# A change to a kernel

A Trainium2 kernel in Tile. Each change is traced through the code before it is run; then its result is given, and at the end why.

## The inputs

From the reference program:

~~~python
D_MODEL = 1024
BATCH = 1
SEQ = 256
DEPTH = 2
DEC_BATCH = 1
DEC_SEQ = 512
PAST_LEN = 128
HEAD_DIM = 64
GRID_W = 64
NA_HEADS = 8
NA_WIN_ROWS = 8
NA_WIN_COLS = 16
NA_QCOLS = 16
NA_KCOLS = 32
GQA_Q_HEADS = 8
GQA_KV_HEADS = 2
AXIAL_THETA = 10000.0
DIFF_HEADS = 8
D_FF = 4 * D_MODEL
ROPE_THETA = 10000.0
Q_BLOCK = 128
NORM_EPS = 1e-6
QK_NORM_EPS = 1e-6
SUBLN_EPS = 1e-5
A_WIDTH = NA_HEADS * HEAD_DIM
B_Q_WIDTH = GQA_Q_HEADS * HEAD_DIM
B_KV_WIDTH = GQA_KV_HEADS * HEAD_DIM
EVEN_IN = 3 * A_WIDTH + B_Q_WIDTH + 2 * B_KV_WIDTH
EVEN_OUT = A_WIDTH + B_Q_WIDTH
EVEN_SPLITS = [A_WIDTH, 2 * A_WIDTH, 3 * A_WIDTH, 3 * A_WIDTH + B_Q_WIDTH,
               3 * A_WIDTH + B_Q_WIDTH + B_KV_WIDTH]
DIFF_WIDTH = 2 * DIFF_HEADS * HEAD_DIM
ODD_IN = 3 * DIFF_WIDTH
ODD_SPLITS = [DIFF_WIDTH, 2 * DIFF_WIDTH]
N_EVEN = (DEPTH + 1) // 2
N_ODD = DEPTH // 2
kernel_name = "hybrid_natten_gqa_diffattn_encoder"
_drawn_inputs = setup_inputs
def setup_inputs(seed: int = 0) -> dict:
    key = jax.random.key(seed)
    ks = jax.random.split(key, 24)
    f32 = jnp.float32
    def normal(k, shape, scale):
        return jax.random.normal(k, shape, dtype=f32) * scale
    def gain(k, shape):
        return 1.0 + 0.02 * jax.random.normal(k, shape, dtype=f32)
    return {
        "x_prompt": normal(ks[0], (BATCH, SEQ, D_MODEL), 1.0),
        "x_sample": normal(ks[1], (DEC_BATCH, DEC_SEQ, D_MODEL), 1.0),
        "ln_mix_e": gain(ks[2], (N_EVEN, D_MODEL)),
        "w_in_e": normal(ks[3], (N_EVEN, D_MODEL, EVEN_IN), D_MODEL ** -0.5),
        "rpb": normal(ks[4], (N_EVEN, NA_HEADS, 2 * NA_WIN_ROWS - 1, 2 * NA_WIN_COLS - 1), 0.02),
        "q_norm_b": gain(ks[5], (N_EVEN, HEAD_DIM)),
        "k_norm_b": gain(ks[6], (N_EVEN, HEAD_DIM)),
        "w_out_e": normal(ks[7], (N_EVEN, EVEN_OUT, D_MODEL), EVEN_OUT ** -0.5),
        "ln_mix_o": gain(ks[8], (N_ODD, D_MODEL)),
        "w_in_o": normal(ks[9], (N_ODD, D_MODEL, ODD_IN), D_MODEL ** -0.5),
        "lambda_q1": normal(ks[10], (N_ODD, HEAD_DIM), 0.1),
        "lambda_k1": normal(ks[11], (N_ODD, HEAD_DIM), 0.1),
        "lambda_q2": normal(ks[12], (N_ODD, HEAD_DIM), 0.1),
        "lambda_k2": normal(ks[13], (N_ODD, HEAD_DIM), 0.1),
        "subln_g": gain(ks[14], (N_ODD, 2 * HEAD_DIM)),
        "w_out_o": normal(ks[15], (N_ODD, DIFF_WIDTH, D_MODEL), DIFF_WIDTH ** -0.5),
        "ln_mlp": gain(ks[16], (DEPTH, D_MODEL)),
        "w_up": normal(ks[17], (DEPTH, D_MODEL, D_FF), D_MODEL ** -0.5),
        "w_down": normal(ks[18], (DEPTH, D_FF, D_MODEL), D_FF ** -0.5),
        "ln_f": gain(ks[19], (D_MODEL,)),
    }
def setup_inputs(seed=0):
    import zlib
    import numpy as np
    out = dict(_drawn_inputs(seed))
    spreads = {}
    factors = {'ln_mix_e': 8.0,
     'rpb': 8.0,
     'q_norm_b': 8.0,
     'k_norm_b': 8.0,
     'ln_mix_o': 5.414,
     'lambda_q1': 200.0,
     'subln_g': 134.715,
     'ln_f': 22.993,
     'lambda_q2': 64.0,
     'lambda_k2': 30.24,
     'ln_mlp': 3.363}
    for name, (base, spread) in spreads.items():
        noise = np.random.default_rng([zlib.crc32(name.encode()), seed]).standard_normal(out[name].shape)
        drawn = base * np.exp(spread * noise) if base else spread * noise
        out[name] = jnp.asarray(drawn.astype(out[name].dtype))
    for name, factor in factors.items():
        out[name] = (out[name] * factor).astype(out[name].dtype)
    return out
~~~

## The kernel

This version passes the check below. Parts that the changes do not touch are left out, as marked.

~~~python
import math
from contextlib import ExitStack
import numpy as np
import concourse.bass as bass
import concourse.tile as tile
from concourse import mybir
from concourse.masks import make_identity
from concourse._compat import with_exitstack
F32 = mybir.dt.float32
F32R = mybir.dt.float32r
AF = mybir.ActivationFunctionType
ALU = mybir.AluOpType
AX = mybir.AxisListType
P = 128
D = 1024
KD = D // P
TS = 512
TP = 256
NT = TS + TP
TT = NT // P
HD = 64
FF = 4 * D
NG = 4
GF = FF // P // NG
SJ = 3
PLAN = ((2, 0), (3, 1), (2, 0), (3, 1), (1, 0), (3, 1), (2, 0))
HT = NT // 2
MO = (0, 4, 1, 5, 2, 6, 3, 7)
MASKED = -3.0e38
LAM_INIT = 0.8 - 0.6 * math.exp(-0.3)
BANKS = {"mm": 3, "at": 5}
SEGS = ((0, TS), (TS, NT))
@with_exitstack
def kernel_body(ctx: ExitStack, tc: tile.TileContext, a: dict, y: bass.AP):
    nc = tc.nc
    cpool = ctx.enter_context(tc.tile_pool(name="cpool", bufs=1))
    wpool = ctx.enter_context(tc.tile_pool(name="wpool", bufs=1))
    xpool = ctx.enter_context(tc.tile_pool(name="xpool", bufs=1))
    spool = ctx.enter_context(tc.tile_pool(name="spool", bufs=8))
    psum = ctx.enter_context(tc.tile_pool(name="psum", bufs=4, space=bass.MemoryType.PSUM))
    dram = ctx.enter_context(tc.tile_pool(name="dram", bufs=1, space=bass.MemoryType.DRAM))
    ident = cpool.tile([P, P], F32, name="ident")
    make_identity(nc, ident)
    ones = cpool.tile([P, 8], F32, name="ones")
    nc.vector.memset(ones, 1.0)
    nhalf = cpool.tile([P, 8], F32, name="nhalf")
    nc.scalar.activation(nhalf, ones, AF.Copy, scale=-0.5)
    ones = ones[:, :2]
    gains = cpool.tile([P, 7, KD], F32, name="gains")
# ... lines 50 to 52 left out
    def ps_tile(tag, name):
        return psum.tile([P, 512], F32, tag=tag, name=name, bufs=BANKS[tag])
    woff = {}
    def wload(src, width, pieces=1):
        off = woff.get(src, 0)
        woff[src] = off + P * width
        raw = wpool.tile([P, 1024], F32, tag="wraw", name="wraw", bufs=3)[:, :width]
        view = a[src][off : off + P * width].rearrange("(p w) -> p w", w=width)
        w = width // pieces
        return raw, [lambda s=slice(i * w, (i + 1) * w): nc.sync.dma_start(raw[:, s], view[:, s]) for i in range(pieces)]
    def wsplit(hi, lo, raw, dve=False):
        if dve:
            nc.vector.tensor_copy(hi, raw)
        else:
            nc.scalar.activation(hi, raw, AF.Copy)
        nc.vector.tensor_tensor(out=lo, in0=raw, in1=hi.bitcast(F32), op=ALU.subtract)
    def whilo(width):
        return (wpool.tile([P, 1024], F32R, tag="whi", name="whi", bufs=4)[:, :width],
                wpool.tile([P, 1024], F32R, tag="wlo", name="wlo", bufs=4)[:, :width])
    def wtile(src, width):
        raw, loads = wload(src, width)
        loads[0]()
        hi, lo = whilo(width)
        wsplit(hi, lo, raw)
        return hi, lo
    def wcol(tiles):
        def col(k, part, c0, w):
            b = (k % 4) * 256 + c0
            return tiles[k // 4][part][:, b : b + w]
        return col
    def wgroup(src):
        return wcol([wtile(src, 1024) for _ in range(2)])
    def split(src, name, gain=None):
        hi = hl[0].tile([P, NT], F32R, tag="xh", name=f"{name}h", bufs=8)
        lo = hl[0].tile([P, NT], F32R, tag="xl", name=f"{name}l", bufs=8)
        halve(hi, lo, src, gain)
        return hi, lo
    def halve(hi, lo, src, gain=None):
        if gain is None:
            nc.scalar.activation(hi, src, AF.Copy)
            nc.vector.tensor_tensor(out=lo, in0=src, in1=hi.bitcast(F32), op=ALU.subtract)
        else:
            nc.scalar.activation(hi, src, AF.Copy, scale=gain)
            nc.vector.scalar_tensor_tensor(out=lo, in0=src, scalar=gain, in1=hi.bitcast(F32), op0=ALU.mult, op1=ALU.subtract)
    hl = [None]
    def open_hl():
        es = ExitStack()
        hl[0] = es.enter_context(tc.tile_pool(name="xhl", bufs=8, side="right", reuse_waits="tile"))
        return es
    def gcol(g, k):
        return gains[:, g, k : k + 1]
    class Norm:
        def __init__(self, temp, seg=(0, NT), acc=None):
            self.temp, self.seg, self.n = temp, slice(*seg), 0
            self.tiles = range(seg[0] // P, seg[1] // P)
            self.acc = cpool.tile([P, NT], F32, tag="acc", name="acc", bufs=1) if acc is None else acc
            self.parts = [self.acc]
# ... lines 110 to 122 left out
        def rstd(self):
            n = len(self.tiles)
            ss = ps_tile("at", "ss")
            for i, t in enumerate(self.tiles):
                for j, part in enumerate(self.parts):
                    nc.tensor.matmul(ss[:, 2 * i : 2 * i + 2], part[:, t * P : (t + 1) * P], ones,
                                     start=j == 0, stop=j == len(self.parts) - 1)
            ms = spool.tile([P, TT], F32, tag="ms", name="ms", bufs=2)[:, :n]
            nc.vector.tensor_scalar(ms, ss[:, 0 : 2 * n : 2], 1.0 / D, 1e-6, op0=ALU.mult, op1=ALU.add)
            rt = cpool.tile([P, TT], F32, tag="rt", name="rt", bufs=2)[:, :n]
            nc.gpsimd.tensor_tensor(out=rt, in0=ms, in1=nhalf[:, :n], op=ALU.pow)
            return rt
        def spread(self, rt, R=None):
            if R is None:
                R = cpool.tile([P, NT], F32, tag="R", name="R", bufs=1)
            for s, e in SEGS:
                ts_ = [t for t in self.tiles if s <= t * P < e]
                if not ts_:
                    continue
                pb = ps_tile("at", "pb")
                for t in ts_:
                    i = self.tiles.index(t)
# ... lines 145 to 148 left out
    def proj_tok(col, xs, t, ps):
        tk = slice(t * P, (t + 1) * P)
        for k in range(KD):
            xh, xl = xs[k]
            for i, (st, part) in enumerate(((xh, 0), (xh, 1), (xl, 0))):
                nc.tensor.matmul(ps[:, :256], st[:, tk], col(k, part, 0, 256),
                                 start=(k == 0 and i == 0), stop=(k == KD - 1 and i == 2))
            if k % 2 == 1:
                yield
    def proj_feat(lhs, xs, nk, pa, pb):
        for k in range(nk):
            xh, xl = xs[k]
            for i, (part, mv) in enumerate(((0, xh), (0, xl), (1, xh))):
                w = lhs(k, part)
                for ps, (s, e) in ((pa, SEGS[0]), (pb, SEGS[1])):
                    nc.tensor.matmul(ps[:, : e - s], w, mv[:, s:e],
                                     start=(k == 0 and i == 0), stop=(k == nk - 1 and i == 2))
            yield
    def run(gen):
        for _ in gen:
            pass
    class Chain:
        def __init__(self, gens):
            self.it = (None for g in gens for _ in g())
            self.n = 0
            self.due = []
        def later(self, steps, fn):
            self.due.append((self.n + steps, fn))
            self.due.sort(key=lambda d: d[0])
        def pull(self, to):
            while self.n < to:
                if next(self.it, self) is self:
                    break
                self.n += 1
                while self.due and self.due[0][0] <= self.n:
                    self.due.pop(0)[1]()
        def drain(self):
            self.pull(1 << 30)
            for _, fn in self.due:
                fn()
            self.due = []
    def attention(units, chain, targets):
        live = []
        n = len(targets) - 1
        for i in range(n):
            a, b = targets[i], targets[i + 1]
            chain.pull(a)
            live.append(units[i]())
            live[-1][0]()
            chain.pull(a + (b - a) // 2)
            if i > 1:
                live.pop(0)[3]()
            if i:
                live[-2][2]()
            chain.pull(b)
            live[-1][1]()
        live[0][3]()
        live[1][2]()
        live[1][3]()
    def evac_halves(pa, pb, fn):
        fn(pa[:, :TS], slice(0, TS))
        fn(pb[:, :TP], slice(TS, NT))
    def scores(name, n, q, k, qs, ks):
        out = [ps_tile("at", name)[:, :n] for _ in range(2)]
        for i, (a_, b_) in enumerate(((0, 0), (0, 1), (1, 0))):
            for h in range(2):
                hp = slice(h * HD, (h + 1) * HD)
                nc.tensor.matmul(out[h], q(a_, hp, qs), k(b_, hp, ks), start=i == 0, stop=i == 2)
        return out
    flip = [0]
    def transposed(pool, blocks, tag, name):
        n = len(blocks)
        pt = ps_tile("at", f"{name}_ps")
        for i, b in enumerate(blocks):
            nc.tensor.transpose(out=pt[:, i * P : (i + 1) * P], in_=b, identity=ident)
        sb = pool.tile([P, 512], F32, tag=tag, name=name)
        flip[0] ^= 1
        if flip[0]:
            nc.vector.tensor_copy(sb[:, : n * P], pt[:, : n * P])
        else:
            nc.scalar.activation(sb[:, : n * P], pt[:, : n * P], AF.Copy)
        return sb
    def o_out(o_tok, o_tile, t, gain=1.0):
        pt = ps_tile("at", "otp")[:, :P]
        nc.tensor.transpose(out=pt, in_=o_tok, identity=ident)
        nc.scalar.activation(o_tile[:, t * P : (t + 1) * P], pt, AF.Copy, scale=gain)
    def ramp(marks):
        r = [int(round(m0 + (m1 - m0) * i / TT)) for m0, m1 in zip(marks, marks[1:]) for i in range(TT)]
        return r + [marks[-1]]
    def xo_tile(name):
        return xpool.tile([P, NT], F32, tag="xo", name=name, bufs=9)
    def even_attention():
        es = ExitStack()
        ap = es.enter_context(tc.tile_pool(name="eattn", bufs=2))
        xs, loads = [], []
        nm = Norm(lambda: ap.tile([P, NT], F32, tag="v", name="sq", bufs=3))
        raws, x0s = [], []
        for i in range(2):
            raw, ld = wload("w_in_e", 1024, 4)
            raws.append(raw)
            for j in range(4):
                k = 4 * i + j
                x0 = xo_tile("x0")
                x0s.append(x0)
                loads.append(lambda x0=x0, k=k: nc.sync.dma_start(x0, a["xT"][:, k, :]))
                loads.append(ld[j])
        for ld in loads:
# ... lines 256 to 267 left out
        qkg = ap.tile([P, 4, HD], F32, tag="qkg", name="qkg", bufs=1)
        nc.scalar.dma_start(qkg, a["qkg"])
        rts, tabs = [], []
        def tables():
            rts.append(nm.rstd())
            for i, sc in ((0, HD ** -0.5), (1, 1.0)):
                tb = ropeE if i else xo_tile("tabq").rearrange("p (a t d) -> p a t d", a=2, d=HD)
                for j in range(2):
                    nc.vector.scalar_tensor_tensor(
                        out=tb[:, j], in0=ropeE[:, j], scalar=sc,
                        in1=qkg[:, 2 * i + j, None, :].broadcast_to([P, TT, HD]), op0=ALU.mult, op1=ALU.mult)
                tabs.append(tb)
        def norm_rope(ps, nh, t, tab, dst):
# ... lines 281 to 285 left out
            ss = spool.tile([P, 4], F32, tag="ss", name="ss")[:, :nh]
            nc.vector.tensor_reduce(out=ss, in_=t0.rearrange("p (h d) -> p h d", d=HD), axis=AX.X, op=ALU.add)
            nc.vector.tensor_scalar(ss, ss, 1.0 / HD, 1e-6, op0=ALU.mult, op1=ALU.add)
            rn = spool.tile([P, 4], F32, tag="rn", name="rn")[:, :nh]
            nc.gpsimd.tensor_tensor(out=rn, in0=ss, in1=nhalf[:, :nh], op=ALU.pow)
            nc.gpsimd.tensor_tensor(out=rn, in0=rn, in1=r.broadcast_to([P, nh]), op=ALU.mult)
            nc.vector.tensor_tensor(out=t1.rearrange("p (h d) -> p h d", d=HD), in0=ps.rearrange("p (h d) -> p h d", d=HD),
# ... lines 293 to 301 left out
            def scale():
                for h in range(nh):
                    c = slice(h * HD, (h + 1) * HD)
                    nc.scalar.activation(t0[:, c], t1[:, c], AF.Copy, scale=rn[:, h : h + 1])
            chain.later(5, scale)
            chain.later(9, lambda: put_T(t0, dst, t))
        def put_T(o, dst, t):
            pt = ps_tile("at", "qkT")
            cs = [slice(i * P, (i + 1) * P) for i in range(len(dst))]
            tk = slice(t * P, (t + 1) * P)
            for c in cs:
                nc.tensor.transpose(out=pt[:, c], in_=o[:, c], identity=ident)
            for c, d in zip(cs, dst):
                nc.scalar.activation(d[:, 0, tk], pt[:, c], AF.Copy)
                nc.vector.tensor_tensor(out=d[:, 1, tk], in0=pt[:, c], in1=d[:, 0, tk].bitcast(F32), op=ALU.subtract)
        def qk(name):
            return ap.tile([P, 2, NT], F32R, tag="qk", name=name, bufs=7)
        kT, gv, gq, nv, nqk = [], [], {}, {}, {}
        def proj_kv():
            col = col0
            kT.append(qk("gk"))
            gv.append(ap.tile([P, 9, P], F32R, tag="v", name="gv", bufs=3)[:, :8, :].rearrange("p (t a) (b d) -> p t (a b) d", a=2, b=2))
            gv.append(ap.tile([P, 2, 4, HD], F32R, tag="gvp", name="gvp", bufs=1))
            pend = []
            for t in range(TT):
                ps = ps_tile("mm" if t < 3 else "at", "kvp")
                yield from proj_tok(col, xs, t, ps)
                pend.append((t, ps))
# ... lines 330 to 333 left out
        def kv_out(t, ps):
            r = rts[0][:, t : t + 1]
            v = gv[t // 4][:, t % 4]
            pv = ps[:, P:256].rearrange("p (h d) -> p h d", d=HD)
            nc.scalar.activation(v[:, 0:4:3], pv, AF.Copy, scale=r)
            nc.vector.scalar_tensor_tensor(out=v[:, 1:3], in0=pv, scalar=r, in1=v[:, 0:4:3].bitcast(F32),
                                           op0=ALU.mult, op1=ALU.subtract)
            norm_rope(ps[:, :P], 2, t, tabs[1], kT)
        def proj_q(s):
            col = wgroup("w_in_e")
            for j in range(2):
                gq[2 * s + j] = qk(f"gq{2 * s + j}")
            for t in range(TT):
                ps = ps_tile("mm", "qp")
                yield from proj_tok(col, xs, t, ps)
                norm_rope(ps[:, :256], 4, t, tabs[0], [gq[2 * s], gq[2 * s + 1]])
        class Values:
            def __init__(self, j, t):
                self.o, self.v, self.tk = o[j], gv[t // 4], slice(t * P, t * P + 256)
                self.parts = [(h, i) for h in range(2) for i in range(0, 4 if t < 4 else 2, 2)]
                self.es, self.live, self.ps, self.last = [], [], None, len(self.parts) - 1
            def turn(self):
                for _ in range(min(2, len(self.parts))):
                    h, i = self.parts.pop(0)
                    pt = ps_tile("at", "gpt_ps")
                    for b in range(2):
                        for t in range(2):
                            nc.tensor.transpose(out=pt[:, b * 256 + t * P : b * 256 + (t + 1) * P],
                                                in_=self.es[t][h][:, (i + b) * P : (i + b + 1) * P], identity=ident)
                    hi = ap.tile([P, 512], F32R, tag="pt", name="gph", bufs=2)
                    lo = ap.tile([P, 512], F32R, tag="ptl", name="gpl", bufs=2)
# ... lines 365 to 367 left out
            def values(self):
                if not self.live:
                    return
                if self.ps is None:
                    self.ps = ps_tile("at", "gpv")
                nk = self.v.shape[1]
                for h, i, hi, lo in self.live:
                    for b in range(2):
                        for mv in (hi, lo):
                            nc.tensor.matmul(self.ps[:, h * 256 : (h + 1) * 256],
                                             self.v[:, i + b, 2 * h : 2 * h + 2].rearrange("p b d -> p (b d)"),
                                             mv[:, b * 256 : (b + 1) * 256],
                                             start=(i + b == 0 and mv is hi), stop=(i + b == nk - 1 and mv is lo))
                self.live = []
                if self.parts:
                    return
                other = ap.tile([P, 256], F32, tag="gother", name="gother", bufs=1)
                for h in range(2):
                    hp, hq = slice(h * HD, (h + 1) * HD), slice((1 - h) * HD, (2 - h) * HD)
                    c = slice(h * 256, (h + 1) * 256)
                    nc.scalar.activation(other[hp], self.ps[hq, c], AF.Copy)
                    nc.vector.tensor_tensor(out=self.o[hp, self.tk], in0=self.ps[hp, c], in1=other[hp], op=ALU.add)
        vals = []
        def gqa_unit(j, t):
# ... lines 392 to 398 left out
            q, k = gq[j], kT[0]
            tk = slice(t * P, (t + 1) * P)
            k0, nk = (0, 4) if t < 4 else (TS, 2)
            ks = slice(k0, k0 + nk * P)
            l2 = spool.tile([P, 2], F32, tag="l2", name="l2")
            def f_s():
                ss = scores("gs", nk * P, lambda i, hp, s: q[hp, i, s], lambda i, hp, s: k[hp, i, s], tk, ks)
                es_ = []
                for h, s in enumerate(ss):
                    m = spool.tile([P, 1], F32, tag="m", name="m")
                    nc.vector.tensor_reduce(out=m, in_=s, axis=AX.X, op=ALU.max, negate=True)
                    e = ap.tile([P, 512], F32, tag="e", name="ge", bufs=6)[:, : nk * P]
                    nc.scalar.activation(e, s, AF.Exp, bias=m, scale=1.0, accum_out=l2[:, h : h + 1])
                    es_.append(e)
                ri = spool.tile([P, 2], F32, tag="ri", name="ri")
                nc.vector.reciprocal(ri, l2)
                nc.vector.tensor_scalar(es_[0], es_[0], ri[:, 0:1], None, op0=ALU.mult)
                nc.gpsimd.tensor_tensor(out=es_[1], in0=es_[1], in1=ri[:, 1:2].broadcast_to([P, nk * P]), op=ALU.mult)
                now.es.append(es_)
            def f_t():
                v = now if t % 2 else prev
                if v:
                    v.turn()
            def f_v():
                v = now if t % 2 else prev
                if v:
                    v.values()
            return f_s, f_t, f_v, lambda: None
        def proj_v(n):
            col = wgroup("w_in_e")
            vs = [ap.tile([P, 9, P], F32, tag="v", name=f"nv{2 * n + j}", bufs=3) for j in range(2)]
            nv[2 * n], nv[2 * n + 1] = vs
            for t in range(TT):
                ps = ps_tile("mm", "vp")
                yield from proj_tok(col, xs, t, ps)
                for j in range(2):
                    nc.scalar.activation(vs[j][:, t, :], ps[:, j * P : (j + 1) * P], AF.Copy, scale=rts[0][:, t : t + 1])
            for v in vs:
                nc.sync.dma_start(v[0:64, 6:9, :], v[64:128, 0:3, :])
                nc.sync.dma_start(v[64:128, 6:9, :], v[0:64, 1:4, :])
        Rs = []
        def proj_pair(p):
            if not Rs:
                Rs.append(nm.spread(rts[0]))
            R = Rs[0]
            col = wgroup("w_in_e")
            nqk[p] = []
            for j, sc in ((0, HD ** -0.5), (1, 1.0)):
                d = qk(f"n{p}_{j}")
                nqk[p].append(d)
                pa, pb = ps_tile("mm", "npa"), ps_tile("mm", "npb")
                yield from proj_feat(lambda k, part: col(k, part, j * P, P), xs, KD, pa, pb)
                tmp = xo_tile("ntmp")
                def ev(ps, s):
                    nc.vector.scalar_tensor_tensor(out=tmp[:, s], in0=ps, scalar=sc, in1=R[:, s], op0=ALU.mult, op1=ALU.mult)
                evac_halves(pa, pb, ev)
                nc.scalar.activation(d[:, 0], tmp, AF.Copy)
                nc.vector.tensor_tensor(out=d[:, 1], in0=tmp, in1=d[:, 0].bitcast(F32), op=ALU.subtract)
        BAND = (0, 64, 192, 256)
        VT = ((0, 1), (6, 7), (7, 8), (2, 3), (4, 5), (4, 5))
        BI = (0, 1, 1, 2, 3, 4)
        nbias = {}
        def na_unit(p, t):
            if t == 0:
                o[4 + p] = xo_tile("no")
            q, k = nqk[p]
            v, o_tile = nv[p], o[4 + p]
            if BI[t] not in nbias or nbias[BI[t]][0] != p:
                b = ap.tile([P, 2, 256], F32, tag="e", name="nbias", bufs=6)
                nc.sync.dma_start(b, a["bias"][p, BI[t]])
                nbias[BI[t]] = (p, b)
            bias = nbias[BI[t]][1]
            tk = slice(t * P, (t + 1) * P)
            k0 = BAND[t] if t < 4 else TS
            ks = slice(k0, k0 + 256)
            l2 = spool.tile([P, 2], F32, tag="l2", name="l2")
            st = {}
            def f_s():
                ss = scores("ns", 256, lambda i, hp, s: q[hp, i, s], lambda i, hp, s: k[hp, i, s], tk, ks)
                e = st["e"] = ap.tile([P, 512], F32, tag="e", name="ne", bufs=6)
                for h, s in enumerate(ss):
                    c = slice(h * 256, (h + 1) * 256)
                    m = spool.tile([P, 1], F32, tag="m", name="m")
                    nc.vector.tensor_tensor_reduce(out=e[:, c], in0=s, in1=bias[:, h], scale=-1.0,
                                                   scalar=3.4e38, op0=ALU.add, op1=ALU.min, accum_out=m)
                    nc.scalar.activation(e[:, c], e[:, c], AF.Exp, bias=m, scale=-1.0, accum_out=l2[:, h : h + 1])
                ri = spool.tile([P, 2], F32, tag="ri", name="ri")
                nc.vector.reciprocal(ri, l2)
                for h in range(2):
                    c = slice(h * 256, (h + 1) * 256)
                    nc.vector.tensor_scalar(e[:, c], e[:, c], ri[:, h : h + 1], None, op0=ALU.mult)
            def f_t():
                st["pt"] = transposed(ap, [st["e"][:, i * P : (i + 1) * P] for i in range(4)], "pt", "npt")
            def f_v():
                pv, pt = ps_tile("at", "npv"), st["pt"]
                for h in range(2):
                    for i in range(2):
                        nc.tensor.matmul(pv[:, h * P : (h + 1) * P], v[:, VT[t][i], :],
                                         pt[:, (2 * h + i) * P : (2 * h + i + 1) * P], start=(i == 0), stop=(i == 1))
                nc.scalar.activation(o_tile[:HD, tk], pv[:HD, :P], AF.Copy)
                nc.vector.tensor_copy(o_tile[HD:, tk], pv[HD:, P:256])
            return f_s, f_t, f_v, lambda: None
        o = [None] * 8
        x = [None] * KD
        G = lambda f, *args: lambda: f(*args)
        chain = Chain([proj_kv, G(proj_q, 0), G(proj_q, 1), G(proj_v, 0), G(proj_pair, 0), G(proj_pair, 1),
                       G(proj_v, 1), G(proj_pair, 2), G(proj_pair, 3),
                       lambda: out_proj("w_out_e", o, lambda m: a["xT"][:, m, :], x, 0)])
        units = [G(gqa_unit, j, t) for j in range(4) for t in range(TT)]
        units += [G(na_unit, p, t) for p in range(4) for t in range(TT)]
        attention(units, chain, ramp((52, 72, 88, 104, 120, 140, 172, 196, 232)))
        chain.drain()
        return o, x, es
    def odd_attention(xs, nm, sg, spill):
        es = ExitStack()
        ap = es.enter_context(tc.tile_pool(name="oattn", bufs=2))
        rope = ap.tile([P, 2, TT, 2, HD // 2], F32, tag="ropeO", name="ropeO", bufs=1)
        nc.scalar.dma_start(rope, a["ropeO"])
        lam = ap.tile([P, 4, HD], F32, tag="lam", name="lam", bufs=1)
        nc.scalar.dma_start(lam, a["lam"])
        lprod = ap.tile([P, 2, HD], F32, tag="lprod", name="lprod", bufs=1)
        nc.vector.tensor_tensor(out=lprod, in0=lam[:, 0:4:2, :], in1=lam[:, 1:4:2, :], op=ALU.mult)
        lsum = ap.tile([P, 2], F32, tag="lsum", name="lsum", bufs=1)
        nc.vector.tensor_reduce(out=lsum, in_=lprod, axis=AX.X, op=ALU.add)
        lexp = ap.tile([P, 2], F32, tag="lexp", name="lexp", bufs=1)
        nc.scalar.activation(lexp, lsum, AF.Exp)
        neglam = ap.tile([P, 1], F32, tag="neglam", name="neglam", bufs=1)
# ... lines 526 to 528 left out
        def proj_v(n):
            col = wgroup("w_in_o")
            v = vs[n] = ap.tile([P, TT, 256], F32, tag="v", name=f"dv{n}", bufs=2)
            for t in range(TT):
                ps = ps_tile("mm", "dvp")
                yield from proj_tok(col, xs, t, ps)
                nc.scalar.activation(v[:, t, :], ps[:, :256], AF.Copy, scale=rt[:, t : t + 1])
        def put_T(o, d, t):
            pt = ps_tile("at", "dqkT")
            tk = slice(t * P, (t + 1) * P)
            for i in range(2):
                nc.tensor.transpose(out=pt[:, i * P : (i + 1) * P], in_=o[:, i * P : (i + 1) * P], identity=ident)
            v = pt[:, :256].rearrange("p (a b) -> p a b", b=P)
            nc.scalar.activation(d[0][:, :, tk], v, AF.Copy)
            nc.vector.tensor_tensor(out=d[1][:, :, tk], in0=v, in1=d[0][:, :, tk].bitcast(F32), op=ALU.subtract)
        def proj_qk(h):
            col = wgroup("w_in_o")
            d = qks[h] = [ap.tile([P, 2, NT], F32R, tag="qk", name=f"d{h}_{i}", bufs=6) for i in range(2)]
            for t in range(TT):
                ps = ps_tile("mm", "dqk")
                yield from proj_tok(col, xs, t, ps)
                r = rt[:, t : t + 1]
                t1 = ap.tile([P, 256], F32, tag="t1", name="t1", bufs=2)
                t2 = ap.tile([P, 256], F32, tag="t2", name="t2", bufs=2)
                for g in range(2):
                    c = slice(g * P, (g + 1) * P)
                    for tt, j in ((t1, 0), (t2, 1)):
                        nc.vector.scalar_tensor_tensor(
                            out=tt[:, c].rearrange("p (a d) -> p a d", d=32),
                            in0=ps[:, c].rearrange("p (a d) -> p a d", d=32), scalar=r,
                            in1=rope[:, j, t, g, None, :].broadcast_to([P, 4, 32]), op0=ALU.mult, op1=ALU.mult)
                o = ap.tile([P, 256], F32, tag="rope_o", name="rope_o", bufs=3)
                ov = o.rearrange("p (g c b d) -> p b g c d", g=2, c=2, b=2)
                v1 = t1.rearrange("p (g b c d) -> p b g c d", g=2, b=2, c=2)
                v2 = t2.rearrange("p (g b c d) -> p b g c d", g=2, b=2, c=2)
                nc.gpsimd.tensor_tensor(out=ov[:, 0], in0=v1[:, 0], in1=v2[:, 1], op=ALU.subtract)
                nc.gpsimd.tensor_tensor(out=ov[:, 1], in0=v1[:, 1], in1=v2[:, 0], op=ALU.add)
                chain.later(7, lambda o=o, t=t: put_T(o, d, t))
        def diff_unit(h, t):
            if t == 0:
                o[h] = xo_tile("do")
            d = qks[h]
            v, o_tile = vs[h // 2], o[h]
            vc = slice((h % 2) * P, (h % 2) * P + P)
            tk = slice(t * P, (t + 1) * P)
            k0, nk = (0, 4) if t < 4 else (TS, 2)
            ks = slice(k0, k0 + nk * P)
            l2 = spool.tile([P, 2], F32, tag="l2", name="l2")
            ri = spool.tile([P, 2], F32, tag="ri", name="ri")
            st = {}
            def f_s():
                es_ = []
                ss = scores("ds", nk * P, lambda i, hp, s: d[i][hp, 0, s], lambda i, hp, s: d[i][hp, 1, s], tk, ks)
                for c, s in enumerate(ss):
                    m = spool.tile([P, 1], F32, tag="m", name="m")
                    nc.vector.tensor_reduce(out=m, in_=s, axis=AX.X, op=ALU.max, negate=True)
                    e = ap.tile([P, 512], F32, tag="e", name="de", bufs=4)[:, : nk * P]
                    nc.scalar.activation(e, s, AF.Exp, bias=m, scale=1.0, accum_out=l2[:, c : c + 1])
                    es_.append(e)
                nc.vector.reciprocal(ri, l2)
                cf = spool.tile([P, 1], F32, tag="cf", name="cf", bufs=2)
                nc.vector.scalar_tensor_tensor(out=cf, in0=ri[:, 1:2], scalar=l2[:, 0:1], in1=neglam, op0=ALU.mult, op1=ALU.mult)
                nc.vector.scalar_tensor_tensor(out=es_[0], in0=es_[1], scalar=cf, in1=es_[0], op0=ALU.mult, op1=ALU.add)
                st["e"] = es_[0]
            def f_t():
                st["pt"] = transposed(ap, [st["e"][:, i * P : (i + 1) * P] for i in range(nk)], "pt", "dpt")
            def f_v():
                pt = st["pt"]
                pv = ps_tile("at", "dpv")[:, :P]
                for i in range(nk):
                    nc.tensor.matmul(pv, pt[:, i * P : (i + 1) * P], v[:, k0 // P + i, vc], start=(i == 0), stop=(i == nk - 1))
                od = ap.tile([P, P], F32, tag="od", name="od", bufs=2)
                nc.scalar.activation(od, pv, AF.Copy, scale=ri[:, 0:1])
                sq = ap.tile([P, P], F32, tag="odq", name="odq", bufs=1)
                ss = spool.tile([P, 1], F32, tag="ss", name="ss")
                nc.scalar.activation(sq, od, AF.Square, accum_out=ss)
                nc.vector.tensor_scalar(ss, ss, 1.0 / P, 1e-5, op0=ALU.mult, op1=ALU.add)
                rn = spool.tile([P, 1], F32, tag="rn", name="rn")
                nc.gpsimd.tensor_tensor(out=rn, in0=ss, in1=nhalf[:, :1], op=ALU.pow)
                st["o"] = ap.tile([P, P], F32, tag="o_tok", name="o_tok", bufs=2)
                nc.vector.tensor_scalar(st["o"], od, rn[:, 0:1], None, op0=ALU.mult)
            def f_o():
                o_out(st["o"], o_tile, t, sg[:, 0:1])
            return f_s, f_t, f_v, f_o
        o = [None] * 8
        x = [None] * KD
        G = lambda f, *args: lambda: f(*args)
        order = []
        for h in range(8):
            order += [G(proj_v, h // 2)] * (h % 2 == 0) + [G(proj_qk, h)]
        chain = Chain(order + [lambda: out_proj("w_out_o", o, lambda m: spill[:, m, :], x, 0)])
        units = [G(diff_unit, h, t) for h in range(8) for t in range(TT)]
        attention(units, chain, ramp((56, 92, 128, 164, 200, 236, 272, 306, 336)))
        chain.drain()
        return o, x, es
    def out_proj(src, o, xsrc, x, part, done=None):
        ks = range(0, 6) if part == 0 else range(6, 8)
        nk = len(ks)
        os_ = [split(o[k], "o") for k in ks]
        for n, m in enumerate(MO):
            if part == 0:
                hi, lo = wtile(src, nk * P)
                base = 0
            else:
                if n % 4 == 0:
                    hi, lo = wtile(src, 4 * nk * P)
                base = (n % 4) * nk * P
            pa, pb = ps_tile("mm", "opa"), ps_tile("mm" if part == 0 else "at", "opb")
            yield from proj_feat(lambda k, prt: (hi, lo)[prt][:, base + k * P : base + (k + 1) * P], os_, nk, pa, pb)
            if part == 0:
                x[m] = xo_tile("x1")
                nc.sync.dma_start(x[m], xsrc(m))
            xm = x[m]
            evac_halves(pa, pb, lambda ps, s: nc.vector.tensor_tensor(out=xm[:, s], in0=ps, in1=xm[:, s], op=ALU.add))
            if done and n % 2:
                done(MO[n - 1])
    def down_lhs(ws, mi):
        return lambda k, part: ws[k // 4][part][:, (k % 4) * 256 + mi * P : (k % 4) * 256 + mi * P + P]
    def final(hs, x, sq):
        acc = cpool.tile([P, NT], F32, tag="acc", name="acc", bufs=1)
        R = cpool.tile([P, NT], F32, tag="R", name="R", bufs=1)
        kept = []
        for i, (s, e) in enumerate(SEGS):
            sl = slice(s, e)
            nm = Norm(sq, (s, e), acc)
            for mq in range(KD // 2):
# ... lines 655 to 657 left out
                for mi in range(2):
                    m = 2 * mq + mi
                    ps = ps_tile("mm", "fin")[:, : e - s]
                    lhs = down_lhs(ws, mi)
                    for k in range(len(hs)):
# ... lines 663 to 674 left out
    def mlp(layer, src, o, x, es):
        g1s, g2s, st, ms, bs, uss = (ExitStack() for _ in range(6))
        hrp = st.enter_context(tc.tile_pool(name=f"hr{layer}", bufs=4, reuse_waits="tile"))
        g1 = g1s.enter_context(tc.tile_pool(name="g1", bufs=4, reuse_waits="tile"))
        g = (G_M0, G_M1)[layer]
        sq = lambda: xo_tile("sq")
        nm = Norm(sq)
        comb = {}
        A, B = slice(0, HT), slice(HT, NT)
        def put(pool, c, j, src, gain=None):
            t = comb[c, j] = pool.tile([P, 2, HT], F32R, tag=f"c{c}" if c else "h", name=f"c{c}", bufs=4)
            halve(t[:, 0], t[:, 1], src, gain)
        def stt(out, x_, s, y_, op):
            nc.vector.scalar_tensor_tensor(out=out, in0=x_, scalar=s, in1=y_, op0=ALU.mult, op1=op)
        def first(j):
            for c, k, tk in ((1, j, B), (0, j, A), (2, j + 4, B), (3, j + 4, A)):
                put(g1 if c else hrp, c, j, x[k][:, tk], gcol(g, k))
        def second():
            ts = []
            for j in range(4):
                xa, xb = x[j], x[j + 4]
                t = up.tile([P, 4, HT], F32, tag="z", name="t", bufs=3)
# ... lines 697 to 707 left out
        up = g2s.enter_context(tc.tile_pool(name="up", bufs=3, side="right", reuse_waits="tile"))
        g2 = g2s.enter_context(tc.tile_pool(name="g2", bufs=4, side="right", reuse_waits="tile"))
        us = uss.enter_context(tc.tile_pool(name="us", bufs=3, side="right", reuse_waits="tile"))
        def weights(plain=False):
# ... lines 712 to 717 left out
            if plain:
                out = {}
                for t, ij in zip(raws, (((0, 0), (1, 1)), ((0, 1), (1, 0)))):
                    hi, lo = whilo(1024)
                    wsplit(hi, lo, t)
# ... lines 723 to 725 left out
            sa, sb = (us.tile([P, 1024], F32, tag="s", name="s", bufs=3) for _ in range(2))
# ... lines 727 to 738 left out
        def product(ps, ws, cs):
            n = len(cs)
            for q, ((part, base), c) in enumerate(zip(ws, cs)):
                for k in range(4):
                    t = comb[c, k]
                    for i, (a_, b_) in enumerate(((0, 0), (0, 1), (1, 0))):
                        nc.tensor.matmul(ps, part[a_][:, base + k * P : base + (k + 1) * P], t[:, b_],
                                         start=q + k + i == 0, stop=q == n - 1 and k == 3 and i == 2)
            return ps
        def bank(n):
            return ps_tile("mm" if n in (6, 7, 3) else "at", "up")[:, :HT]
        def add(out, x_, y_, op=ALU.add):
            nc.vector.tensor_tensor(out=out, in0=x_, in1=y_, op=op)
        R, H, wait = [], [], []
        def finish(z):
            nc.vector.scalar_tensor_tensor(out=z, in0=z, scalar=0.0, in1=R[0][:, None, :].broadcast_to([P, 2, NT]),
                                           op0=ALU.max, op1=ALU.mult)
            nc.scalar.activation(z, z, AF.Square)
            H.append(dram.tile([P, 2, NT], F32, name=f"H{layer}_{len(H)}"))
            nc.scalar.dma_start(H[-1], z)
        def ztile():
            return up.tile([P, 4, HT], F32, tag="z", name="z", bufs=3).rearrange("p (i n) t -> p i (n t)", n=2)
        def plain(w):
            z = ztile()
            for i in range(2):
                for n, (c, sl) in enumerate((((1, 2), B), ((0, 3), A))):
                    ps = product(bank(6 * n), [w[i, 0], w[i, 1]], c)
                    nc.scalar.activation(z[:, i, sl], ps, AF.Copy)
            wait.append(z)
        both = [weights(True) for _ in range(2)]
        plain(both[0])
        second()
        plain(both[1])
        ops = {}
        def load(mp):
            hr = [hrp.tile([P, NT], F32, tag="h", name="hr", bufs=4) for _ in range(2)]
            for i in range(2):
                nc.sync.dma_start(hr[i], H[mp][:, i])
            return hr
        def read(mps, places):
            hs = []
            for mp in mps:
                hr = load(mp)
                for i in range(2):
                    pool, tag, bufs = places.pop(0)
                    if tag == "c3":
                        hi, lo = (pool.tile([P, 2, HT], F32R, tag=tag, name="c3", bufs=bufs).rearrange("p a t -> p (a t)") for _ in range(2))
                    else:
                        hp = pool.tile([P, 2, NT], F32R, tag=tag, name="hp", bufs=bufs)
                        hi, lo = hp[:, 0], hp[:, 1]
                    halve(hi, lo, hr[i])
                    hs.append((hi, lo))
            return hs
        used = {3: 0, 6: 0}
        def slot(n):
            i = used[n]
            used[n] += 1
            if n == 3:
                pool, bufs = (pa_, 5) if i % 12 < 5 else (ph_, 7)
            else:
                pool, bufs = (pm_, 3) if i % 8 < 3 else (ph_, 5)
            return pool.tile([P, 2, HT * n // 3], F32R, tag=f"c{n}", name=f"c{n}", bufs=bufs)
        def pair(mp):
# ... lines 802 to 804 left out
            t = pa_.tile([P, 3, HT], F32, tag="t", name="dt", bufs=1)
            n6, n7, t4 = (t[:, i] for i in range(3))
            def small(src, scale=None):
                c = slot(3)
                halve(c[:, 0], c[:, 1], src, scale)
                return c[:, 0], c[:, 1]
            def large(src):
                c = slot(6)
                halve(c[:, 0], c[:, 1], src)
                return [(c[:, 0, h], c[:, 1, h]) for h in (A, B)]
# ... lines 815 to 823 left out
        def down_weights():
# ... lines 825 to 832 left out
            sb = pa_.tile([P, NT], F32, tag="s", name="s", bufs=1)
# ... lines 834 to 844 left out
        def down_pair(mps, q, w):
            xs1, xs2 = x[2 * q], x[2 * q + 1]
            x11, x12, x21, x22 = xs1[:, B], xs1[:, A], xs2[:, B], xs2[:, A]
            u, v, r = ps_tile("at", "du")[:, :HT], ps_tile("at", "dv")[:, :HT], ps_tile("mm", "dr")[:, :HT]
            def prod(ps, n, start):
                part, base = w[n]
                for j, mp in enumerate(mps):
                    c = ops[mp][n]
                    for i, (a_, b_) in enumerate(((0, 0), (0, 1), (1, 0))):
                        nc.tensor.matmul(ps, part[a_][:, base + j * P : base + (j + 1) * P], c[b_],
                                         start=start and j + i == 0, stop=j == SJ - 1 and i == 2, skip_group_check=not start)
            def put(xd, ps, op=ALU.add):
                nc.vector.tensor_tensor(out=xd, in0=xd, in1=ps, op=op)
# ... lines 858 to 871 left out
        for mp in range(2, FF // 256):
            w = weights()
            z = ztile()
            z12, z11, z22, z21 = z[:, 0, A], z[:, 0, B], z[:, 1, A], z[:, 1, B]
            one = lambda n: product(bank(n), [w[n]], [n])
            if mp == 2:
                for k in range(KD):
# ... lines 879 to 883 left out
            if mp == FF // 256 - 1:
                uss.close()
                g1s.close()
                pa_ = g1s.enter_context(tc.tile_pool(name=f"dna{layer}", bufs=4, reuse_waits="tile"))
                hs = read(range(PLAN[0][0]), [(pa_, "hp", 4)] * 4)
            add(z12, one(6), z11)
            add(z11, p2, z11)
# ... lines 891 to 903 left out
        pm_ = ms.enter_context(tc.tile_pool(name=f"dnm{layer}", bufs=3, reuse_waits="tile"))
        ph_ = bs.enter_context(tc.tile_pool(name=f"dnh{layer}", bufs=3, reuse_waits="tile"))
        def plain_down(hs, then):
            for mq in range(KD // 2):
                ws = [wtile("w_down", min(len(hs), 4) * 256) for _ in range((len(hs) + 3) // 4)]
                for mi in range(2):
                    m = 2 * mq + mi
                    pa, pb = ps_tile("mm", "dna"), ps_tile("at", "dnb")
                    run(proj_feat(down_lhs(ws, mi), hs, len(hs), pa, pb))
                    xm = x[m]
                    evac_halves(pa, pb, lambda ps, s: nc.vector.tensor_tensor(out=xm[:, s], in0=ps, in1=xm[:, s], op=ALU.add))
                    then(xm, m)
        plain_down(hs, lambda xm, m: None)
        at = PLAN[0][0]
        for n, pairs in PLAN[1:-1]:
            mps = range(at, at + n)
            at += n
            if pairs:
                w = down_weights()
# ... lines 923 to 926 left out
            else:
                plain_down(read(mps, [(pa_, "hp", 4)] * 4), lambda xm, m: None)
        hs = read(range(at, FF // 256), [(pa_, "hp", 4)] * 4)
        bs.close()
        es, nxt, nn = None, [], None
        if layer == 1:
            final(hs, x, sq)
        else:
            es, nn = open_hl(), Norm(sq)
            def then(xm, m):
                nxt.append(split(xm, "x", gcol(G_O, m)))
                nn.add(xm)
            plain_down(hs, then)
            spill = dram.tile([P, KD, NT], F32, name="spill")
# ... lines 941 to 951 left out
    sg = cpool.tile([P, 1], F32, name="sg")
# ... lines 953 to 957 left out
def _rope(pos, dim):
    inv = np.float32(1.0) / np.power(10000.0, np.arange(0, dim, 2, dtype=np.float32) / np.float32(dim), dtype=np.float64).astype(np.float32)
    ang = (pos.astype(np.float32)[:, None] * inv[None, :]).astype(np.float64)
    return np.cos(ang).astype(np.float32), np.sin(ang).astype(np.float32)
def _orders():
    ps = np.arange(TS).reshape(8, 64).T.reshape(-1)
    pp = np.arange(TP).reshape(4, 64).T.reshape(-1)
    return ps, pp
def _tok(tab):
    return np.ascontiguousarray(np.moveaxis(tab.reshape(TT, P, *tab.shape[1:]), 0, 1))
def _bias(rpb):
    out = np.full((8, P, 5, 256), MASKED, dtype=rpb.dtype)
    def fill(i, qrow, qcol, krow, kcol):
        win0 = np.clip(qcol - 8, 0, 48)[:, None]
        ok = (kcol[None] >= win0) & (kcol[None] < win0 + 16)
        dr = np.where(ok, krow[None] - qrow[:, None] + 7, 0)
        dc = np.where(ok, kcol[None] - qcol[:, None] + 15, 0)
        out[:, :, i, :] = np.where(ok[None], rpb[:, dr, dc], out[:, :, i, :])
# ... lines 976 to 981 left out
def _blk(w, cols):
    w = w[:, cols].reshape(2, 4, P, -1)
    return np.ascontiguousarray(w.transpose(0, 2, 1, 3)).reshape(-1)
# ... lines 985 to 1008 left out
    def out_layout(w):
        w = w.reshape(8, P, KD, P)
        w = w[:, :, list(MO)]
        p0 = w[:6].transpose(2, 1, 0, 3).reshape(-1)
        p1 = w[6:].reshape(2, P, 2, 4, P).transpose(2, 1, 3, 0, 4).reshape(-1)
        return np.concatenate([p0, p1])
# ... lines 1015 to 1024 left out
        at = 0
# ... lines 1026 to 1052 left out
def kernel(**inputs):
# ... lines 1054 to 1058 left out
    for name, v in lay.items():
        v = np.ascontiguousarray(v)
        arrays[f"in_{name}_dram"] = v
        aps[name] = nc.dram_tensor(f"in_{name}_dram", v.shape, mybir.dt.from_np(v.dtype), kind="ExternalInput").ap()
    y = nc.dram_tensor("out_0_dram", (P, KD, NT), F32, kind="ExternalOutput").ap()
# ... lines 1064 to 1073 left out
~~~

## The check

Each version is built for the chip and then run in the instruction-level simulator with its race detector on. The run must end, and the outputs must be finite and agree with the reference within bounds. A version can fail by a data race, a semaphore race, a deadlock, NaN or inf, wrong values, a read of memory that it has not written, or a refusal by the build. The simulator fills memory that was never written with NaN and refuses most reads of bytes that still belong to an earlier tile. Tile gives a tile its slot at its first write; tiles of one tag take their slots in the order in which the code first writes them, while other ready work may be reordered; a deadlock over slots is found when the kernel is built.

## Change 1, to the kernel above

~~~diff
--- before.py
+++ after.py
@@ -208,8 +208,8 @@
     def evac_halves(pa, pb, fn):
         fn(pa[:, :TS], slice(0, TS))
         fn(pb[:, :TP], slice(TS, NT))
-    def scores(name, n, q, k, qs, ks):
-        out = [ps_tile("at", name)[:, :n] for _ in range(2)]
+    def scores(name, n, q, k, qs, ks, out=None):
+        out = out or [ps_tile("at", name)[:, :n] for _ in range(2)]
         for i, (a_, b_) in enumerate(((0, 0), (0, 1), (1, 0))):
             for h in range(2):
                 hp = slice(h * HD, (h + 1) * HD)
@@ -232,9 +232,17 @@
         pt = ps_tile("at", "otp")[:, :P]
         nc.tensor.transpose(out=pt, in_=o_tok, identity=ident)
         nc.scalar.activation(o_tile[:, t * P : (t + 1) * P], pt, AF.Copy, scale=gain)
-    def ramp(marks):
-        r = [int(round(m0 + (m1 - m0) * i / TT)) for m0, m1 in zip(marks, marks[1:]) for i in range(TT)]
+    def ramp(marks, steps):
+        r = [int(round(m0 + (m1 - m0) * i / n)) for m0, m1, n in zip(marks, marks[1:], steps) for i in range(n)]
         return r + [marks[-1]]
+    def joined(unit, j, i):
+        shared = []
+        def banks(name):
+            if not shared:
+                shared.append([ps_tile("at", name) for _ in range(2)])
+            return shared[0]
+        both = [unit(j, t, banks) for t in (2 * i, 2 * i + 1)]
+        return [lambda fs=fs: [f() for f in fs] for fs in zip(*both)]
     def xo_tile(name):
         return xpool.tile([P, NT], F32, tag="xo", name=name, bufs=9)
     def even_attention():
@@ -458,7 +466,7 @@
         VT = ((0, 1), (6, 7), (7, 8), (2, 3), (4, 5), (4, 5))
         BI = (0, 1, 1, 2, 3, 4)
         nbias = {}
-        def na_unit(p, t):
+        def na_unit(p, t, banks):
             if t == 0:
                 o[4 + p] = xo_tile("no")
             q, k = nqk[p]
@@ -474,7 +482,8 @@
             l2 = spool.tile([P, 2], F32, tag="l2", name="l2")
             st = {}
             def f_s():
-                ss = scores("ns", 256, lambda i, hp, s: q[hp, i, s], lambda i, hp, s: k[hp, i, s], tk, ks)
+                ss = scores("ns", 256, lambda i, hp, s: q[hp, i, s], lambda i, hp, s: k[hp, i, s], tk, ks,
+                            [b[:, t % 2 * 256 : t % 2 * 256 + 256] for b in banks("ns")])
                 e = st["e"] = ap.tile([P, 512], F32, tag="e", name="ne", bufs=6)
                 for h, s in enumerate(ss):
                     c = slice(h * 256, (h + 1) * 256)
@@ -505,8 +514,8 @@
                        G(proj_v, 1), G(proj_pair, 2), G(proj_pair, 3),
                        lambda: out_proj("w_out_e", o, lambda m: a["xT"][:, m, :], x, 0)])
         units = [G(gqa_unit, j, t) for j in range(4) for t in range(TT)]
-        units += [G(na_unit, p, t) for p in range(4) for t in range(TT)]
-        attention(units, chain, ramp((52, 72, 88, 104, 120, 140, 172, 196, 232)))
+        units += [G(joined, na_unit, p, i) for p in range(4) for i in range(TT // 2)]
+        attention(units, chain, ramp((52, 72, 88, 104, 120, 140, 172, 196, 232), (TT,) * 4 + (TT // 2,) * 4))
         chain.drain()
         return o, x, es
     def odd_attention(xs, nm, sg, spill):
@@ -564,7 +573,7 @@
                 nc.gpsimd.tensor_tensor(out=ov[:, 0], in0=v1[:, 0], in1=v2[:, 1], op=ALU.subtract)
                 nc.gpsimd.tensor_tensor(out=ov[:, 1], in0=v1[:, 1], in1=v2[:, 0], op=ALU.add)
                 chain.later(7, lambda o=o, t=t: put_T(o, d, t))
-        def diff_unit(h, t):
+        def diff_unit(h, t, banks):
             if t == 0:
                 o[h] = xo_tile("do")
             d = qks[h]
@@ -578,11 +587,12 @@
             st = {}
             def f_s():
                 es_ = []
-                ss = scores("ds", nk * P, lambda i, hp, s: d[i][hp, 0, s], lambda i, hp, s: d[i][hp, 1, s], tk, ks)
+                out = None if t < 4 else [b[:, t % 2 * 256 : t % 2 * 256 + 256] for b in banks("ds")]
+                ss = scores("ds", nk * P, lambda i, hp, s: d[i][hp, 0, s], lambda i, hp, s: d[i][hp, 1, s], tk, ks, out)
                 for c, s in enumerate(ss):
                     m = spool.tile([P, 1], F32, tag="m", name="m")
                     nc.vector.tensor_reduce(out=m, in_=s, axis=AX.X, op=ALU.max, negate=True)
-                    e = ap.tile([P, 512], F32, tag="e", name="de", bufs=4)[:, : nk * P]
+                    e = ap.tile([P, 512], F32, tag="e", name="de", bufs=6)[:, : nk * P]
                     nc.scalar.activation(e, s, AF.Exp, bias=m, scale=1.0, accum_out=l2[:, c : c + 1])
                     es_.append(e)
                 nc.vector.reciprocal(ri, l2)
@@ -617,8 +627,8 @@
         for h in range(8):
             order += [G(proj_v, h // 2)] * (h % 2 == 0) + [G(proj_qk, h)]
         chain = Chain(order + [lambda: out_proj("w_out_o", o, lambda m: spill[:, m, :], x, 0)])
-        units = [G(diff_unit, h, t) for h in range(8) for t in range(TT)]
-        attention(units, chain, ramp((56, 92, 128, 164, 200, 236, 272, 306, 336)))
+        units = [G(joined, diff_unit, h, i) for h in range(8) for i in range(TT // 2)]
+        attention(units, chain, ramp((56, 92, 128, 164, 200, 236, 272, 306, 336), (TT // 2,) * 8))
         chain.drain()
         return o, x, es
     def out_proj(src, o, xsrc, x, part, done=None):
~~~

### Trace

1. Hunks in order.
- `scores` gains `out=None`. The caller may supply two PSUM slices; otherwise two "at" tiles are taken.
- `ramp` gains `steps`. `joined` is new: it makes units 2i and 2i+1 with one lazy pair of "at" banks and calls their four stages pairwise.
- `na_unit` takes `banks` and writes its scores to columns `t % 2 * 256` onward.
- Even `units` and `ramp`: 24 GQA units and 12 NA pairs.
- `diff_unit` takes `banks`, uses them for t of 4 and 5 only, and tag "e" goes from 4 to 6 buffers.
- Odd `units` and `ramp`: 24 pairs, three targets per head.

2. Does the second unit's `start` damage the first unit's scores in a shared bank? `[f() for f in fs]` runs `f_s` of t wholly before `f_s` of t+1. The three matmuls of t into a bank are issued and its readers traced before the first matmul of t+1. The Trainium skill's PSUM page says `first_mm` clears bits over the bank and not data, and t's group has already ended. The matmul of t+1 and the Vector or Scalar reader of t touch one tile, so the same-bank dependency puts that matmul after the reader, and the reader after t's matmuls. The two row halves `hp` still write different banks. The columns are 0:256 and 256:512 of a 512-wide tile. Closed.

3. Are there enough slots? "at" has 5 banks: the shared two are held only through `f_s`, then one at a time. Even "e" has 6: a pair needs at most two biases and two `ne`, with `nbias` for BI 1 carried from t=1 to t=2. That makes at most 4, because `f_t` of the same trip frees the `ne` tiles. "pt" has 2: both are read by `f_v` of the next trip, ahead of that trip's `f_t`. "o_tok" has 2: `live.pop(0)[3]()` precedes `live[-2][2]()`. Odd "e" needs 4 of 6. `ri` needs 4 of 8.

4. Does the odd side still fit? Printed tiles with small ones at 32 bytes: oattn 79,968; xhl 49,152; xpool 27,648; wpool 45,056; cpool 7,040; spool 1,408. Together they make 210,272 bytes, against about 208 KiB. Lines 50-52 and 526-528 are left out, so this holds only for what is printed; nothing printed overflows.

5. Target counts: even has 4·6 + 4·3 + 1 = 37 targets for 36 units, odd has 8·3 + 1 = 25 for 24. `attention` uses n = len − 1, so both agree.

6. The pairs stretch the pipeline in chain steps. Does `out_proj`, the last generator of the chain, still come after the writes of `o[0]` to `o[5]` that it splits at its start? Even side first: kv 24, two q 48, v 24, two pairs 32, v 24, two pairs 32 give 184 yields before `out_proj`; its 48 make 232, the final mark. `out_proj` begins inside step 185. The last NA pair of p=1 writes `o[5]` in `f_v` on the first trip of p=2: a = 172, b = 180, half point 176. 176 is below 185, so the even side holds.

7. Among the even tiles whose order in their tag moved: `o[7]` is now first written at 208 + 6 = 214, after x1 number 3 (step 209) instead of before it. With "xo" at 9, the tenth live tile is still the last x1. `nv3` is first written in code near step 133, before p=0 finishes with `nv0`, and p=0 needs nothing that `nv3` blocks. No cycle appears.

8. Odd side, same question. `proj_v` runs 4 times and `proj_qk` 8 times, each 6 token tiles by 4 yields: 12·24 = 288 yields before `out_proj`, and 288 + 48 = 336, the last mark. The 289th `next` resumes after the last yield of `proj_qk` 7, finishes it and enters `out_proj`, which runs `os_ = [split(o[k], "o") for k in ks]` with ks 0 to 5 before its own first yield.

9. When is `o[5]` complete? In `diff_unit` the write is `f_o`, the fourth stage, and `attention` runs it two trips after the unit. Head 5's last pair (t=4, 5) is unit 5·3 + 2 = 17, so its `f_o` is on trip 19, the second pair of head 6. Head 6's marks are 272 and 306 over 3 steps: 272 + 34/3 rounds to 283, and 272 + 68/3 rounds to 295. Trip 19 has a = 283, b = 295.

10. Order inside trip 19: `chain.pull(a)` to 283, `f_s`, then `chain.pull(a + (b - a) // 2)` to 283 + 6 = 289, and only then `if i > 1: live.pop(0)[3]()`. `pull` loops `while self.n < to`, so at n = 288 it calls `next` once more. That call is the 289th and enters `out_proj`. The splits of `o[0]` to `o[5]` are therefore traced before head 5's `f_o` for t=4 and 5.

11. Could the six-step form have had the same order? There head 5's t=5 has its `f_o` on head 6's t=1: a = 278, b = 283, half point 280, nine steps short of 289. The change moved the write past the boundary by exactly one step.

12. What does the split read? `halve(hi, lo, src)` reads the whole [128, 768] of `o[5]` on the Scalar and Vector engines. By then `o_out` has written columns 0 to 511 only (t=0 to 3). Columns 512 to 767 have no writer in the trace before this read. Tile orders accesses by trace order, so the later `o_out` waits for the split as write-after-read; scheduling cannot turn it round. `o[5]` sits in an "xo" slot that earlier tiles used, so those bytes are a former tile's or were never written.

13. Heads 0 to 4 finish earlier: head 4's last `f_o` is on trip 16, near step 254. The other odd tags hold: `v` number 2 is first written at 149, after head 1's last `f_v` at 134, and every `put_T` is due before its head's mark.

14. Weighing: shared banks, slots and printed space close. The one fault is fixed by integer arithmetic in the trace and occurs on every schedule: `out_proj` of the odd layer reads 256 columns of `o[5]` before they are written. The forecast is a refused read of unwritten or foreign bytes, ahead of any NaN or wrong value in the output.

Verdict before the run: it reads memory that it has not written, or goes out of bounds (chance of passing: 4 in 100).

### Result

The version read memory that it had not written, or went out of bounds.

~~~text
RuntimeError: Attempt to read data for sbuf tensor do_12638 (id: 1782) accessed memory that's potentially conflicting with
  - sq_9095 (line 247, id: 1200)
~~~

## Trying a fix

Steps 8 to 12 found this fault. The refused tensor `do_12638` is likely step 12's `o[5]`, allocated as "do" by `xo_tile`. Its unwritten columns 512 to 767 still carry `sq_9095`, the "xo" tile made at line 247. Head 5's last `f_o` must precede chain step 289.

~~~diff
--- before.py
+++ after.py
@@ -629,5 +629,5 @@
         chain = Chain(order + [lambda: out_proj("w_out_o", o, lambda m: spill[:, m, :], x, 0)])
         units = [G(joined, diff_unit, h, i) for h in range(8) for i in range(TT // 2)]
-        attention(units, chain, ramp((56, 92, 128, 164, 200, 236, 272, 306, 336), (TT // 2,) * 8))
+        attention(units, chain, ramp((56, 92, 128, 164, 200, 236, 272, 303, 336), (TT // 2,) * 8))
         chain.drain()
         return o, x, es
~~~

Head 6's targets become 272, 282, 293 and 303. Trip 19 pulls to 287 before head 5's last `f_o`, so the split in call 289 follows it, with one spare step. Head 7 starts at 303, past its last `put_T` at 295. Its first write to `o[7]` moves to 330, before the seventh x1, yet the tenth live "xo" tile remains the last x1. A later fault hidden by the first read is the main risk. Chance of passing: 90 in 100.

The patched version passed the check.

The run confirms the cure in the simulator; the patched version was not run on a chip. All the pairs and shared banks stay, and no dependency is added by hand: one mark moves, so `f_o` is traced after a pull to 287. Head 6's units now span 31 chain steps instead of 34, and head 7's 33 instead of 30. The even side needs no such mend, with 176 before 185. The margin is one step.

## Why change 1 failed

The rule that decides is the code's own trace order, together with the checker's refusal of an earlier tile's bytes: Tile orders a read only after writes traced before it. With six units per head, the same `f_o` followed a pull to only 280, and that distance alone protected the split. A chip would be harmed too: by the code, the stale columns feed the projection matmuls. This is not run.

The trace in hindsight. The forecast was right. Step 10 decided it, and steps 8, 9 and 11 hold as recounted. The byte sum in step 4 rests on left-out lines, as it says; the patched version's pass settles that doubt, since it keeps the six "e" buffers and builds. The message settles step 12's alternative: the bytes were a former tile's. The pass also settles, for the simulator, the shared banks of step 2 and the moved even tags of step 7.

To carry over. When units of a software pipeline are merged while a separate chain advances by step targets, recount the chain step at which each late stage now runs against the step at which a consumer in the chain first reads its output, the half-trip pull included.
